# A change to a kernel

A Trainium2 kernel in Tile. Each change is traced through the code before it is run; then its result is given, and at the end why.

## The inputs

From the reference program:

~~~python
D_MODEL = 1024
BATCH = 1
SEQ = 512
DEPTH = 1
MEM_LEN = 256
N_BRANCH = 3
MIX_W = D_MODEL // 2
CONV_K = 3
SB_HEADS = 8
SB_HEAD_DIM = MIX_W // SB_HEADS
SB_BLOCK = 128
RET_HEADS = 4
RET_HEAD_DIM = MIX_W // RET_HEADS
RET_CHUNK = 128
XA_HEADS = 4
XA_HEAD_DIM = D_MODEL // XA_HEADS
D_FF = 4 * D_MODEL
ROPE_BASE = 10000.0
EPS = 1e-6
SPLIT_POINTS = tuple(MIX_W * i for i in range(1, 11))
IN_COLS = 10 * MIX_W + N_BRANCH * D_MODEL
kernel_name = "hybrid_gated_conv_stickbreak_retention_block"
_drawn_inputs = setup_inputs
def setup_inputs(seed: int = 0) -> dict:
    key = jax.random.key(seed)
    ks = jax.random.split(key, 20)
    f32 = jnp.float32
    def nrm(k, shape, scale):
        return jax.random.normal(k, shape, f32) * scale
    return {
        "x": nrm(ks[0], (BATCH, SEQ, D_MODEL), 1.0),
        "mem": nrm(ks[1], (BATCH, MEM_LEN, D_MODEL), 1.0),
        "norm_mix_g": 1.0 + nrm(ks[2], (DEPTH, D_MODEL), 0.02),
        "w_in": nrm(ks[3], (DEPTH, D_MODEL, IN_COLS), D_MODEL ** -0.5),
        "b_gate": nrm(ks[4], (DEPTH, N_BRANCH, D_MODEL), 0.02),
        "conv_w": nrm(ks[5], (DEPTH, CONV_K, MIX_W), CONV_K ** -0.5),
        "conv_b": nrm(ks[6], (DEPTH, MIX_W), 0.02),
        "ret_norm_g": 1.0 + nrm(ks[7], (DEPTH, MIX_W), 0.02),
        "w_branch": nrm(ks[8], (DEPTH, N_BRANCH, MIX_W, D_MODEL), MIX_W ** -0.5),
        "w_o": nrm(ks[9], (DEPTH, D_MODEL, D_MODEL), D_MODEL ** -0.5),
        "norm_xa_g": 1.0 + nrm(ks[10], (DEPTH, D_MODEL), 0.02),
        "norm_mem_g": 1.0 + nrm(ks[11], (DEPTH, D_MODEL), 0.02),
        "w_xq": nrm(ks[12], (DEPTH, D_MODEL, D_MODEL), D_MODEL ** -0.5),
        "w_xkv": nrm(ks[13], (DEPTH, D_MODEL, 2 * D_MODEL), D_MODEL ** -0.5),
        "w_xo": nrm(ks[14], (DEPTH, D_MODEL, D_MODEL), D_MODEL ** -0.5),
        "norm_mlp_g": 1.0 + nrm(ks[15], (DEPTH, D_MODEL), 0.02),
        "w_up": nrm(ks[16], (DEPTH, D_MODEL, D_FF), D_MODEL ** -0.5),
        "w_down": nrm(ks[17], (DEPTH, D_FF, D_MODEL), D_FF ** -0.5),
        "final_g": 1.0 + nrm(ks[18], (D_MODEL,), 0.02),
    }
def setup_inputs(seed=0):
    import zlib
    import numpy as np
    out = dict(_drawn_inputs(seed))
    spreads = {}
    factors = {'b_gate': 8.0,
     'conv_b': 5.815,
     'ret_norm_g': 8.0,
     'norm_xa_g': 8.0,
     'norm_mem_g': 8.0,
     'norm_mlp_g': 9.959,
     'final_g': 8.51}
    for name, (base, spread) in spreads.items():
        noise = np.random.default_rng([zlib.crc32(name.encode()), seed]).standard_normal(out[name].shape)
        drawn = base * np.exp(spread * noise) if base else spread * noise
        out[name] = __import__('jax').numpy.asarray(drawn.astype(out[name].dtype))
    for name, factor in factors.items():
        out[name] = (out[name] * factor).astype(out[name].dtype)
    return out
~~~

## The kernel

This version passes the check below.

~~~python
from contextlib import ExitStack
import numpy as np
import concourse.bass as bass
import concourse.tile as tile
from concourse import mybir
from concourse.masks import make_identity
from concourse._compat import with_exitstack
F32 = mybir.dt.float32
F32R = mybir.dt.float32r
AF = mybir.ActivationFunctionType
ALU = mybir.AluOpType
P = 128
T = 512
D = 1024
KT = D // P
NT = T // P
MEM = 256
W = 512
SBH, SBD = 8, 64
RH, RD = 4, 128
XH, XD = 4, 256
FF = 4096
EPS = 1e-6
CW = 1024
C_BG, C_CW, C_CB, C_RG = 0, 24, 36, 40
C_N = 44
UNITS, SCRS = 31, 12
RAWS, WBUFS, AHEAD = 3, 5, 1
@with_exitstack
def trunk_kernel(ctx: ExitStack, tc: tile.TileContext, x, mem, par, rot, dqd, kdec, g_mix, g_xa, g_mem, g_mlp,
                 g_fin, w_in, w_br, w_o, w_xq, w_xk, w_xv, w_xo, w_up, w_down, out):
    nc = tc.nc
    te, act, dve, pool = nc.tensor, nc.scalar, nc.vector, nc.gpsimd
    const = ctx.enter_context(tc.tile_pool(name="const", bufs=1))
    wpool = ctx.enter_context(tc.tile_pool(name="wpool", bufs=1))
    upool = ctx.enter_context(tc.tile_pool(name="upool", bufs=1))
    spool = ctx.enter_context(tc.tile_pool(name="spool", bufs=1))
    small = ctx.enter_context(tc.tile_pool(name="small", bufs=4))
    psum = ctx.enter_context(tc.tile_pool(name="psum", bufs=4, space=bass.MemoryType.PSUM))
    def unit(name, shape=(P, 2, 512), dt=F32R):
        return upool.tile(list(shape), dt, name=name, tag="u", bufs=UNITS)
    def scr(name, shape=(P, 512), dt=F32):
        return spool.tile(list(shape), dt, name=name, tag="s", bufs=SCRS)
    def mmps(name="mm"):
        return psum.tile([P, 512], F32, name=name, tag="mm", bufs=4)
    def atps(name="at"):
        return psum.tile([P, 512], F32, name=name, tag="at", bufs=4)
    class Split:
        def __init__(self, name, n, cols=512):
            self.per = 1024 // cols
            self.n, self.cols = n, cols
            self.h = [unit(name + "_h", (P, self.per, cols)) for _ in range(n // self.per)]
            self.l = [unit(name + "_l", (P, self.per, cols)) for _ in range(n // self.per)]
        def __call__(self, k):
            return self.h[k // self.per][:, k % self.per, :], self.l[k // self.per][:, k % self.per, :]
        def span(self, k, n, sl):
            assert k % self.per + n <= self.per
            u, o = k // self.per, k % self.per
            return self.h[u][:, o:o + n, sl], self.l[u][:, o:o + n, sl]
    ident = const.tile([P, P], F32, name="ident")
    make_identity(nc, ident)
    half = const.tile([P, 4], F32, name="half")
    pool.memset(half, -0.5)
    ones = const.tile([P, 512], F32, name="ones")
    pool.memset(ones, 1.0)
    prm = const.tile([P, C_N], F32, name="prm")
    kdt = const.tile([P, RH], F32, name="kdt")
    def load_g(g, eng=None):
        g_bc = unit("g_bc", (P, D), F32)
        (eng or act).dma_start(out=g_bc, in_=g.rearrange("(o d) -> o d", o=1).broadcast_to([P, D]))
        return g_bc
    def load_x():
        xs = [unit("x", (P, D), F32) for _ in range(NT)]
        for t in range(NT):
            act.dma_start(out=xs[t], in_=x[t * P:(t + 1) * P, :])
        return xs
    class Stream:
        def __init__(self, keys):
            self.keys = keys
            self.raw, self.parts = {}, {}
            self.nd = self.ns = 0
        def load(self, n):
            while self.nd < min(n, len(self.keys)):
                raw = wpool.tile([P, CW], F32, name="w_raw", bufs=RAWS)
                t, c = self.keys[self.nd]
                nc.sync.dma_start(out=raw, in_=t[c])
                self.raw[self.nd] = raw
                self.nd += 1
        def pump(self, i, ahead):
            while self.ns < min(len(self.keys), i + ahead):
                self.load(self.ns + RAWS)
                raw = self.raw.pop(self.ns)
                wh = wpool.tile([P, CW], F32R, name="w_hi", bufs=WBUFS)
                wl = wpool.tile([P, CW], F32R, name="w_lo", bufs=WBUFS)
                act.copy(out=wh, in_=raw)
                dve.tensor_tensor(out=wl, in0=raw, in1=wh.bitcast(F32), op=ALU.subtract)
                self.parts[self.ns] = (wh, wl)
                self.ns += 1
    plan = []
    def item(fn, *chunks):
        plan.append((chunks, fn))
    def capture(build):
        n = len(plan)
        build()
        got = plan[n:]
        del plan[n:]
        return got
    def run_plan():
        keys, index = [], {}
        for chunks, _ in plan:
            for t, c in chunks:
                k = (t.tensor.name, c)
                if k not in index:
                    index[k] = len(keys)
                    keys.append((t, c))
        st = S["stream"] = Stream(keys)
        done = 0
        for chunks, fn in plan:
            if chunks:
                ids = [index[(t.tensor.name, c)] for t, c in chunks]
                new = max(done, max(ids) + 1)
                st.pump(new, AHEAD)
                done = new
                fn(*[st.parts[i] for i in ids])
            else:
                fn()
        plan.clear()
    def split(hi, lo, src):
        act.copy(out=hi, in_=src)
        dve.tensor_tensor(out=lo, in0=src, in1=hi.bitcast(F32), op=ALU.subtract)
    def split_scaled(hi, lo, src, s):
        act.activation(out=hi, in_=src, func=AF.Copy, scale=s)
        dve.scalar_tensor_tensor(out=lo, in0=src, scalar=s, in1=hi.bitcast(F32),
                                 op0=ALU.mult, op1=ALU.subtract)
    def mm3(ps, lh, ll, rh, rl, first, last):
        te.matmul(ps, lh, rh, start=first, stop=False)
        te.matmul(ps, lh, rl, start=False, stop=False)
        te.matmul(ps, ll, rh, start=False, stop=last)
    def wv(w, a):
        return [t.rearrange("p (a b) -> p a b", a=a) for t in w]
    def proj_t(ps, w, a, sl=slice(None), nk=8, c0=0):
        wh, wl = wv(w, nk)
        for k in range(nk):
            ah, al = a(k)
            mm3(ps, wh[:, k, c0:c0 + P], wl[:, k, c0:c0 + P], ah[:, sl], al[:, sl], k == 0, k == nk - 1)
    def proj_m(ps, ws, a, t, k0, nk):
        for i, w in enumerate(ws):
            wh, wl = wv(w, 2)
            for j in range(2):
                k = k0 + 2 * i + j
                ah, al = a(k)
                sl = slice(t * P, (t + 1) * P)
                mm3(ps, ah[:, sl], al[:, sl], wh[:, j, :], wl[:, j, :], k == 0, k == nk - 1)
    def items_m(src, c0, a, done, nt=NT, tok_outer=False):
        chunks = [(src, c0 + i) for i in range(4)]
        if tok_outer:
            pss = {}
            for t in range(nt):
                def mm(*ws, t=t):
                    pss[t] = mmps()
                    proj_m(pss[t], ws, a(), t, 0, 8)
                item(mm, *chunks)
                item(lambda t=t: done(t, pss[t]))
        else:
            pss = []
            for i in range(4):
                def fn(w, i=i):
                    if i == 0:
                        pss.extend(mmps() for _ in range(nt))
                    for t in range(nt):
                        proj_m(pss[t], [w], a(), t, 2 * i, 8)
                        if i == 3:
                            done(t, pss[t])
                item(fn, chunks[i])
    def rstd_of(ms, n):
        r = small.tile([P, n], F32, name="rstd")
        pool.tensor_tensor(out=r, in0=ms, in1=half[:, :n], op=ALU.pow)
        return r
    def sumsq(src, c, ss, dst):
        cs = slice(c * 512, (c + 1) * 512)
        act.activation(out=dst[:, cs], in_=src[:, cs], func=AF.Square, accum_out=ss[:, c:c + 1])
    def norm_rstd(ss):
        ms = small.tile([P, 1], F32, name="ms")
        dve.tensor_tensor(out=ms, in0=ss[:, 0:1], in1=ss[:, 1:2], op=ALU.add)
        dve.tensor_scalar(out=ms, in0=ms, scalar1=1.0 / D, scalar2=EPS, op0=ALU.mult, op1=ALU.add)
        return rstd_of(ms, 1)
    def norm_begin(key, src):
        S["xn", key] = unit("xn", (P, D), F32)
        S["ss", key] = small.tile([P, 2], F32, name="ss", bufs=6)
        sumsq(src, 0, S["ss", key], S["xn", key])
    def norm_end(key, src, g_bc):
        xn, ss = S["xn", key], S.pop(("ss", key))
        sumsq(src, 1, ss, xn)
        r = norm_rstd(ss)
        dve.scalar_tensor_tensor(out=xn, in0=src, scalar=r, in1=g_bc, op0=ALU.mult, op1=ALU.mult)
    def norm_T(key, dst, t):
        xn = S.pop(("xn", key))
        for g in range(2):
            ps = atps()
            for k in range(4):
                c = g * 4 + k
                te.transpose(ps[:, k * P:(k + 1) * P], xn[:, c * P:(c + 1) * P], ident)
            pv = ps.rearrange("p (a b) -> p a b", a=4)
            for o in range(0, 4, dst.per):
                hi, lo = dst.span(g * 4 + o, dst.per, slice(t * P, (t + 1) * P))
                split(hi, lo, pv[:, o:o + dst.per, :])
    S = {}
    def first_loads():
        xs = S["xs"] = [unit("x", (P, D), F32) for _ in range(NT)]
        ld = lambda t: nc.sync.dma_start(out=xs[t], in_=x[t * P:(t + 1) * P, :])
        st = S["stream"]
        ld(0)
        S["g"] = load_g(g_mix, nc.sync)
        act.preload_act_table_set("natural_log_exp_and_others")
        st.load(2)
        ld(1)
        st.load(3)
        ld(2)
        ld(3)
        act.dma_start(out=prm, in_=par)
        act.dma_start(out=kdt, in_=kdec)
        S["hT"] = Split("hT", KT)
    def norm_x0(t):
        norm_begin(t, S["xs"][t])
        norm_end(t, S["xs"][t], S["g"])
    hT = lambda: S["hT"]
    item(first_loads)
    item(lambda: norm_x0(0))
    item(lambda: norm_T(0, S["hT"], 0))
    def item_t(fn, src, c, a=hT, sl=slice(None)):
        def go(w):
            ps = mmps()
            proj_t(ps[:, sl], w, a(), sl)
            fn(ps)
        item(go, (src, c))
    sec = lambda i: 4 * i
    def sv_alloc():
        S["v"] = [unit("sb_v", (P, 2, 4, 2 * SBD)) for _ in range(4)]
    def sv_done(t, ps):
        for i in range(2):
            dst = S["v"][2 * i + t // 2][:, t % 2]
            split(dst[:, :, 0:SBD], dst[:, :, SBD:2 * SBD],
                  ps[:, i * 256:(i + 1) * 256].rearrange("p (a d) -> p a d", a=4))
    item(sv_alloc)
    sv = capture(lambda: items_m(w_in, sec(5), hT, sv_done, tok_outer=True))
    for t in range(NT):
        plan.append(sv[2 * t])
        if t < NT - 1:
            item(lambda t=t: norm_x0(t + 1))
        plan.append(sv[2 * t + 1])
        if t < NT - 1:
            item(lambda t=t: norm_T(t + 1, S["hT"], t + 1))
    def sq_done(m):
        def fn(ps):
            q = S["sq", m] = unit("sb_q")
            split_scaled(q[:, 0, :], q[:, 1, :], ps, SBD ** -0.5)
        return fn
    def sk_done(m):
        def fn(ps):
            k = S["sk", m] = unit("sb_k")
            split(k[:, 0, :], k[:, 1, :], ps)
        return fn
    def diag(ap):
        pool.affine_select(out=ap, in_=ap, pattern=[[-1, P]], base=0, channel_multiplier=1,
                           compare_op=ALU.is_gt, fill=0.0)
    def sb_scores(hd, tb):
        hp, e = divmod(hd, 2)
        q, k = S["sq", hp], S["sk", hp]
        rows = slice(64 * e, 64 * e + 64)
        s = (tb + 1) * P
        tsl = slice(tb * P, s)
        z = atps("z")
        mm3(z[:, :s], q[rows, 0, tsl], q[rows, 1, tsl], k[rows, 0, :s], k[rows, 1, :s], True, True)
        e1 = scr("sb_e")
        act.activation(out=e1[:, :s], in_=z[:, :s], func=AF.Abs)
        act.activation(out=e1[:, :s], in_=e1[:, :s], func=AF.Exp, scale=-1.0)
        act.activation(out=e1[:, :s], in_=e1[:, :s], func=AF.Ln, bias=1.0)
        dve.scalar_tensor_tensor(out=e1[:, :s], in0=z[:, :s], scalar=0.0, in1=e1[:, :s],
                                 op0=ALU.max, op1=ALU.add)
        diag(e1[:, tsl])
        suf = scr("sb_suf")
        dve.tensor_tensor_scan(out=suf[:, :s][:, ::-1], data0=ones[:, :s], data1=e1[:, :s][:, ::-1],
                               initial=0.0, op0=ALU.mult, op1=ALU.add)
        dve.tensor_tensor(out=suf[:, :s], in0=z[:, :s], in1=suf[:, :s], op=ALU.subtract)
        act.activation(out=suf[:, :s], in_=suf[:, :s], func=AF.Exp)
        diag(suf[:, tsl])
        S["a", hd, tb] = suf
    def sb_transpose(hd, tb):
        a = S.pop(("a", hd, tb))
        n = tb + 1
        aps = atps("aT")
        for sb in range(n):
            te.transpose(aps[:, sb * P:(sb + 1) * P], a[:, sb * P:(sb + 1) * P], ident)
        src = aps[:, :n * P].rearrange("p (a b) -> p a b", b=P)
        if tb == 0:
            S["aT", hd, 0] = unit("sb_a0", (P, 2, 4, P))
        if tb == 2:
            S["aT", hd, 1] = [unit("sb_a1", (P, 8, P)) for _ in range(2)]
        if tb < 2:
            u = S["aT", hd, 0]
            hi, lo = u[:, 0], u[:, 1]
            o = tb
        else:
            hi, lo = S["aT", hd, 1]
            o = 3 * (tb - 2)
        split(hi[:, o:o + n, :], lo[:, o:o + n, :], src)
    def sb_out(hd, tp):
        if tp == 0:
            S["o", hd] = atps("o")
        o = S["o", hd]
        hl = S.pop(("aT", hd, tp))
        hl = [hl[:, 0], hl[:, 1]] if tp == 0 else hl
        ostart = [0, 1] if tp == 0 else [0, 3]
        nblk = 1 if tp == 0 else 3
        for sb in range(nblk + 1):
            vv = S["v"][2 * (hd // 4) + sb // 2][:, sb % 2, hd % 4, :]
            for i in range(2):
                if sb < nblk:
                    step = ostart[1] - ostart[0]
                    rhs = hl[i][:, sb:sb + step + 1:step, :]
                    dst = o[:, 2 * tp * P:(2 * tp + 2) * P]
                else:
                    rhs = hl[i][:, ostart[1] + sb, :]
                    dst = o[:, (2 * tp + 1) * P:(2 * tp + 2) * P]
                te.matmul(dst, vv, rhs, start=sb == 0 and i == 0, stop=sb == nblk and i == 1,
                          skip_group_check=True)
        if tp == 1:
            hp, e = divmod(hd, 2)
            rows = slice(64 * e, 64 * e + 64)
            if e == 0:
                S["op", hp] = scr("sb_o")
            op = S["op", hp]
            act.copy(out=op[rows, :], in_=o[64:128, :])
            dve.tensor_tensor(out=op[rows, :], in0=o[0:64, :], in1=op[rows, :], op=ALU.add)
            if e == 1:
                u = S["sb", hp] = unit("sb_out")
                split(u[:, 0, :], u[:, 1, :], op)
                del S["op", hp]
            del S["o", hd]
    def branch(name):
        return lambda: (lambda k: (S[name, k][:, 0, :], S[name, k][:, 1, :]))
    def cc_done(m):
        def fn(ps):
            S["cc"] = scr("cv_c")
            act.copy(out=S["cc"], in_=ps)
        return fn
    def ch_done(m):
        def fn(ps):
            u = S["cu"] = scr("cv_u", (P, 514))
            pool.memset(u[:, 0:2], 0.0)
            dve.tensor_tensor(out=u[:, 2:514], in0=ps, in1=S["cc"], op=ALU.mult)
        return fn
    def cb_done(m):
        def fn(ps):
            u, cv = S["cu"], S["cc"]
            w_ = lambda i: prm[:, C_CW + i * 4 + m:C_CW + i * 4 + m + 1]
            dve.tensor_scalar(out=cv, in0=u[:, 0:512], scalar1=w_(0),
                              scalar2=prm[:, C_CB + m:C_CB + m + 1], op0=ALU.mult, op1=ALU.add)
            for i in (1, 2):
                dve.scalar_tensor_tensor(out=cv, in0=u[:, i:i + 512], scalar=w_(i), in1=cv,
                                         op0=ALU.mult, op1=ALU.add)
            dve.tensor_tensor(out=cv, in0=ps, in1=cv, op=ALU.mult)
            o = S["cv", m] = unit("cv_out")
            split(o[:, 0, :], o[:, 1, :], cv)
        return fn
    def ret_tables():
        S["rot"] = unit("rot", (P, 2, 512), F32)
        S["dqd"] = unit("dqd", (P, 2, RH, P), F32)
        act.dma_start(out=S["rot"], in_=rot)
        act.dma_start(out=S["dqd"], in_=dqd)
        S["rv"] = [unit("r_v", (P, 2, 512), F32) for _ in range(2)]
    def rv_done(t, ps):
        act.copy(out=S["rv"][t // 2][:, t % 2, :], in_=ps)
    def rot_done(h, i):
        def fn(ps):
            if i == 0:
                S["rqk", h] = unit("r_qk", (P, 2, 512), F32)
            dst = S["rqk", h][:, i, :]
            sw = scr("r_sw")
            act.copy(out=sw[0:64, :], in_=ps[64:128, :])
            act.copy(out=sw[64:128, :], in_=ps[0:64, :])
            pool.tensor_tensor(out=sw, in0=sw, in1=S["rot"][:, 1, :], op=ALU.mult)
            dve.tensor_tensor(out=dst, in0=ps, in1=S["rot"][:, 0, :], op=ALU.mult)
            dve.tensor_tensor(out=dst, in0=dst, in1=sw, op=ALU.add)
        return fn
    def t_item(fn, s, m):
        item_t(fn, w_in, sec(s) + m)
    t_item(sq_done(0), 3, 0)
    t_item(sk_done(0), 4, 0)
    def sqk(m):
        t_item(sq_done(m), 3, m)
        t_item(sk_done(m), 4, m)
    def conv(m):
        t_item(cc_done(m), 1, m)
        t_item(ch_done(m), 2, m)
        t_item(cb_done(m), 0, m)
    def rqk(h):
        t_item(rot_done(h, 0), 6, h)
        t_item(rot_done(h, 1), 7, h)
    def fillers():
        sqk(1), conv(0), conv(1), conv(2), sqk(2), conv(3)
        item(ret_tables)
        rqk(0), sqk(3), rqk(1), rqk(2), rqk(3)
        items_m(w_in, sec(8), hT, rv_done, tok_outer=True)
    steps = [(hd, tb) for hd in range(SBH) for tb in range(NT)]
    fill = capture(fillers)
    def dec(i, h):
        return S["dqd"][:, i, h:h + 1, :].broadcast_to([P, NT, P])
    v4 = lambda ap: ap.rearrange("p (n i) -> p n i", n=NT)
    gam = [float(1.0 - 2.0 ** (-5.0 - h)) for h in range(RH)]
    def rg_done(h):
        def fn(ps):
            sg = S["sg", h] = scr("r_sg")
            act.activation(out=sg, in_=ps, func=AF.Sigmoid)
            dve.tensor_tensor(out=sg, in0=ps, in1=sg, op=ALU.mult)
        return fn
    def ret_a(h):
        qk = S["rqk", h]
        hs = slice(h * P, (h + 1) * P)
        sc = atps("sc")
        kt_ = atps("kt")
        for n in range(NT):
            sl = slice(n * P, (n + 1) * P)
            te.matmul(sc[:, sl], qk[:, 1, sl], qk[:, 0, sl], start=True, stop=True)
            if n < NT - 1:
                te.transpose(kt_[:, sl], qk[:, 1, sl], ident)
        scT = S["scT", h] = scr("r_sc")
        dve.tensor_tensor(out=v4(scT), in0=v4(sc), in1=dec(0, h), op=ALU.mult)
        kd = scr("r_kd")
        act.activation(out=kd[:, :3 * P], in_=kt_[:, :3 * P], func=AF.Copy, scale=kdt[:, h:h + 1])
        qd = S["qd", h] = scr("r_qd")
        pool.tensor_tensor(out=v4(qd), in0=v4(qk[:, 0, :]), in1=dec(1, h), op=ALU.mult)
        kv = atps("kv")
        for n in range(NT - 1):
            sl = slice(n * P, (n + 1) * P)
            te.matmul(kv[:, sl], kd[:, sl], S["rv"][n // 2][:, n % 2, hs], start=True, stop=True)
        st = S["st", h] = scr("r_st")
        act.copy(out=st[:, 0:P], in_=kv[:, 0:P])
        for n in range(1, NT - 1):
            sl = slice(n * P, (n + 1) * P)
            dve.scalar_tensor_tensor(out=st[:, sl], in0=st[:, (n - 1) * P:n * P], scalar=gam[h] ** P,
                                     in1=kv[:, sl], op0=ALU.mult, op1=ALU.add)
    def ret_b(h):
        hs = slice(h * P, (h + 1) * P)
        o = atps("ro")
        scT, qd, st = S.pop(("scT", h)), S.pop(("qd", h)), S.pop(("st", h))
        for n in range(NT):
            sl = slice(n * P, (n + 1) * P)
            te.matmul(o[:, sl], scT[:, sl], S["rv"][n // 2][:, n % 2, hs], start=True, stop=n == 0)
            if n > 0:
                te.matmul(o[:, sl], qd[:, sl], st[:, (n - 1) * P:n * P], start=False, stop=True)
        mv = small.tile([P, NT, 2], F32, name="r_mv")
        for n in range(NT):
            bs = small.tile([P, 6], F32, name="r_bs")
            dve.bn_stats(out=bs, in_=o[:, n * P:(n + 1) * P])
            dve.bn_aggr(out=mv[:, n, :], in_=bs)
        ve = small.tile([P, NT], F32, name="r_ve")
        dve.tensor_scalar(out=ve, in0=mv[:, :, 1], scalar1=EPS, scalar2=None, op0=ALU.add)
        rs = rstd_of(ve, NT)
        on = S["on", h] = scr("r_on")
        for n in range(NT):
            sl = slice(n * P, (n + 1) * P)
            dve.tensor_scalar(out=on[:, sl], in0=o[:, sl], scalar1=mv[:, n, 0:1],
                              scalar2=rs[:, n:n + 1], op0=ALU.subtract, op1=ALU.mult)
    def ret_c(h):
        on, sg = S.pop(("on", h)), S.pop(("sg", h))
        oT = atps("roT")
        for n in range(NT):
            sl = slice(n * P, (n + 1) * P)
            te.transpose(oT[:, sl], on[:, sl], ident)
        dve.scalar_tensor_tensor(out=sg, in0=oT, scalar=prm[:, C_RG + h:C_RG + h + 1], in1=sg,
                                 op0=ALU.mult, op1=ALU.mult)
        u = S["rt", h] = unit("rt_out")
        split(u[:, 0, :], u[:, 1, :], sg)
    def gates(n, name):
        for d in range(KT):
            def fn(wg, wb, d=d):
                ps = mmps()
                proj_t(ps, wg, hT())
                gt = scr("gt")
                bcol = C_BG + n * KT + d
                act.activation(out=gt, in_=ps, func=AF.Sigmoid, bias=prm[:, bcol:bcol + 1])
                ps2 = mmps()
                proj_t(ps2, wb, branch(name)(), nk=4, c0=(d % 2) * P)
                if n == 0 and d % 2 == 0:
                    S["mg", d // 2] = unit("mg", (P, 2, 512), F32)
                m = S["mg", d // 2][:, d % 2, :]
                if n == 0:
                    dve.tensor_tensor(out=m, in0=ps2, in1=gt, op=ALU.mult)
                else:
                    dve.tensor_tensor(out=gt, in0=ps2, in1=gt, op=ALU.mult)
                    dve.tensor_tensor(out=m, in0=m, in1=gt, op=ALU.add)
                if n == 2:
                    if d == 0:
                        S["mgs"] = Split("mgs", KT)
                    hi, lo = S["mgs"](d)
                    split(hi, lo, m)
            item(fn, (w_in, 40 + n * KT + d), (w_br, n * 4 + d // 2))
    def second():
        for h in range(RH):
            t_item(rg_done(h), 9, h)
        gates(0, "cv")
    g = capture(second)
    nfill = 0
    nafter = 0
    for i in range(len(steps) + 2):
        if i < len(steps):
            item(lambda st=steps[i]: sb_scores(*st))
        else:
            plan.append(g[nafter])
            nafter += 1
        want = min(len(fill), (i + 1) * len(fill) // len(steps) + 1)
        while nfill < want:
            plan.append(fill[nfill])
            nfill += 1
        if 1 <= i <= len(steps):
            item(lambda st=steps[i - 1]: sb_transpose(*st))
        if 2 <= i:
            hd, tb = steps[i - 2]
            if tb % 2 == 1:
                item(lambda hd=hd, tb=tb: sb_out(hd, tb // 2))
    chain = [(ret_a, 0), (ret_a, 1), (ret_b, 0), (ret_b, 1), (ret_c, 0), (ret_a, 2), (ret_c, 1),
             (ret_a, 3), (ret_b, 2), (ret_b, 3), (ret_c, 2), (ret_c, 3)]
    for it, (f, h) in zip(g[nafter:] + [None] * nafter, chain):
        if it:
            plan.append(it)
        item(lambda f=f, h=h: f(h))
    def mem_norm():
        g_bc = load_g(g_mem)
        S["mT"] = Split("mT", KT, MEM)
        for t in range(2):
            m_sb = unit("m_sb", (P, D), F32)
            act.dma_start(out=m_sb, in_=mem[t * P:(t + 1) * P, :])
            norm_begin(t, m_sb)
            norm_end(t, m_sb, g_bc)
            norm_T(t, S["mT"], t)
    gates(1, "sb")
    item(mem_norm)
    gates(2, "rt")
    def add_x(c):
        def done(t, ps):
            dst = S["x"][t][:, c * 512:(c + 1) * 512]
            dve.tensor_tensor(out=dst, in0=ps, in1=dst, op=ALU.add)
        return done
    def reload_x():
        S["x"] = load_x()
    def proj_norm(src, a, g, after):
        items_m(src, 0, a, add_x(0))
        def begin():
            S["g"] = load_g(g)
            S["hT"] = Split("hT", KT)
            for t in range(NT):
                norm_begin(t, S["x"][t])
        item(begin)
        its = capture(lambda: items_m(src, 4, a, add_x(1), tok_outer=True))
        for t in range(NT):
            plan.extend(its[2 * t:2 * t + 2])
            item(lambda t=t: norm_end(t, S["x"][t], S["g"]))
            if t > 0:
                item(lambda t=t: norm_T(t - 1, S["hT"], t - 1))
        after(lambda: item(lambda: norm_T(NT - 1, S["hT"], NT - 1)))
    item(reload_x)
    def xk_alloc():
        S["kT"] = Split("xk", KT, MEM)
        S["xv"] = Split("xv", 2, D)
    item(xk_alloc)
    def xk_done(d):
        def fn(ps):
            hi, lo = S["kT"](d)
            split(hi, lo, ps[:, :MEM])
        return fn
    def xv_done(c):
        def fn(t, ps):
            hi, lo = S["xv"](t)
            cs = slice(c * 512, (c + 1) * 512)
            split(hi[:, cs], lo[:, cs], ps)
        return fn
    def kv_proj(last_T):
        for d in range(KT):
            item_t(xk_done(d), w_xk, d, a=lambda: S["mT"], sl=slice(0, MEM))
            if d == 3:
                last_T()
        items_m(w_xv, 0, lambda: S["mT"], xv_done(0), nt=2)
    proj_norm(w_o, lambda: S["mgs"], g_xa, kv_proj)
    def xq_done(d):
        def fn(ps):
            if d == 0:
                S["xq"] = Split("xq", KT)
            hi, lo = S["xq"](d)
            split_scaled(hi, lo, ps, XD ** -0.5)
        return fn
    def xa_scores(h, tp):
        sc = atps("xsc")
        for i in range(2):
            sl = slice((2 * tp + i) * P, (2 * tp + i + 1) * P)
            for k in range(2):
                d = 2 * h + k
                qh, ql = S["xq"](d)
                mm3(sc[:, i * MEM:(i + 1) * MEM], qh[:, sl], ql[:, sl], *S["kT"](d), k == 0, k == 1)
        nmx = small.tile([P, 2], F32, name="x_mx")
        dve.tensor_reduce(out=nmx, in_=sc.rearrange("p (a b) -> p a b", a=2),
                          axis=mybir.AxisListType.X, op=ALU.max)
        dve.tensor_scalar(out=nmx, in0=nmx, scalar1=-1.0, scalar2=None, op0=ALU.mult)
        p = S["xp", h, tp] = scr("x_p")
        sm = small.tile([P, 2], F32, name="x_sm")
        for i in range(2):
            act.activation(out=p[:, i * MEM:(i + 1) * MEM], in_=sc[:, i * MEM:(i + 1) * MEM],
                           func=AF.Exp, bias=nmx[:, i:i + 1], accum_out=sm[:, i:i + 1])
        dve.reciprocal(out=sm, in_=sm)
        for i in range(2):
            dve.tensor_scalar(out=p[:, i * MEM:(i + 1) * MEM], in0=p[:, i * MEM:(i + 1) * MEM],
                              scalar1=sm[:, i:i + 1], scalar2=None, op0=ALU.mult)
    def xa_transpose(h, tp):
        p = S.pop(("xp", h, tp))
        pp = atps("xpp")
        for i in range(2):
            for k in range(2):
                te.transpose(pp[:, (k * 2 + i) * P:(k * 2 + i + 1) * P],
                             p[:, i * MEM + k * P:i * MEM + (k + 1) * P], ident)
        if tp == 0:
            S["pT", h] = [unit("xpT") for _ in range(2)]
        hi, lo = S["pT", h]
        sl = slice(tp * 2 * P, (tp + 1) * 2 * P)
        split(hi[:, :, sl], lo[:, :, sl], pp.rearrange("p (a b) -> p a b", a=2))
    def xa_out(h):
        if h == 0:
            S["xo"] = Split("xo", KT)
        ph, pl = S.pop(("pT", h))
        for d in (2 * h, 2 * h + 1):
            ps = mmps()
            cs = slice(d * P, (d + 1) * P)
            for m in range(2):
                vh, vl = S["xv"](m)
                mm3(ps, vh[:, cs], vl[:, cs], ph[:, m, :], pl[:, m, :], m == 0, m == 1)
            hi, lo = S["xo"](d)
            split(hi, lo, ps)
    xv1 = capture(lambda: items_m(w_xv, 4, lambda: S["mT"], xv_done(1), nt=2))
    for i in range(KT + 4):
        if i < KT:
            item_t(xq_done(i), w_xq, i)
        else:
            plan.append(xv1[i - KT])
        h, tp = divmod(i - 2, 2)
        if 0 <= h < XH:
            item(lambda h=h, tp=tp: xa_scores(h, tp))
        h, tp = divmod(i - 3, 2)
        if 0 <= h < XH:
            item(lambda h=h, tp=tp: xa_transpose(h, tp))
            if tp == 1 and h < 2:
                item(lambda h=h: xa_out(h))
    item(lambda: xa_out(2))
    item(lambda: xa_out(3))
    def up_done(d):
        def fn(ps):
            if d == 0:
                S["u"] = Split("u", KT)
            r = scr("relu")
            act.activation(out=r, in_=ps, func=AF.Relu)
            dve.tensor_tensor(out=r, in0=r, in1=r, op=ALU.mult)
            hi, lo = S["u"](d)
            split(hi, lo, r)
        return fn
    def first_up(last_T):
        n, pss = 4, {}
        for half_ in range(2):
            for d in range(n):
                def go(w, d=d, half_=half_):
                    if half_ == 0:
                        pss[d] = mmps()
                    sl = slice(256 * half_, 256 * half_ + 256)
                    proj_t(pss[d][:, sl], w, hT(), sl)
                    if half_ == 1:
                        up_done(d)(pss[d])
                item(go, (w_up, d))
                if half_ == 0 and d == 1:
                    last_T()
        for d in range(n, KT):
            item_t(up_done(d), w_up, d)
    proj_norm(w_xo, lambda: S["xo"], g_mlp, first_up)
    for r in range(4):
        if r > 0:
            for d in range(KT):
                item_t(up_done(d), w_up, KT * r + d)
        items_m(w_down, 8 * r, lambda: S["u"], add_x(0))
        if r < 3:
            items_m(w_down, 8 * r + 4, lambda: S["u"], add_x(1))
    def final_begin():
        S["g"] = load_g(g_fin)
        for t in range(NT):
            norm_begin(t, S["x"][t])
    def final(t):
        y, ss = S["xn", t], S["ss", t]
        sumsq(S["x"][t], 1, ss, y)
        r = norm_rstd(ss)
        for c, eng in ((0, nc.sync), (1, act)):
            cs = slice(c * 512, (c + 1) * 512)
            dve.scalar_tensor_tensor(out=y[:, cs], in0=S["x"][t][:, cs], scalar=r, in1=S["g"][:, cs],
                                     op0=ALU.mult, op1=ALU.mult)
            eng.dma_start(out=out[t * P:(t + 1) * P, cs], in_=y[:, cs])
    item(final_begin)
    its = capture(lambda: items_m(w_down, 28, lambda: S["u"], add_x(1), tok_outer=True))
    for t in range(NT):
        plan.extend(its[2 * t:2 * t + 2])
        item(lambda t=t: final(t))
    run_plan()
def _tables():
    f = np.float32
    pos = np.arange(T, dtype=f)
    inv = (f(10000.0) ** (-np.arange(0, RD, 2, dtype=f) / f(RD))).astype(f)
    ang = (pos[:, None] * inv[None, :]).astype(f).astype(np.float64)
    cos, sin = np.cos(ang).T, np.sin(ang).T
    lg = np.log1p(-np.exp2(-5.0 - np.arange(RH)))
    i = np.arange(P, dtype=np.float64)
    scale = RD ** -0.5
    rel = i[None, :] - i[:, None]
    rot, dqd, kd = np.zeros((P, 2, T)), np.zeros((P, 2, RH, P)), np.zeros((P, RH))
    rot[:, 0] = np.concatenate([cos, cos], 0)
    rot[:, 1] = np.concatenate([-sin, sin], 0)
    for h in range(RH):
        dqd[:, 0, h] = np.where(rel >= 0, np.exp(np.maximum(rel, 0) * lg[h]), 0) * scale
        dqd[:, 1, h] = np.exp((i + 1) * lg[h])[None, :]
        kd[:, h] = np.exp((P - 1 - i) * lg[h]) * scale
    return rot.astype(f), dqd.astype(f), kd.astype(f)
def _pack_t(w):
    n = w.shape[1]
    return w.reshape(KT, P, n // P, P).transpose(2, 1, 0, 3).reshape(n // P, P, CW)
def _pack_m(w):
    k, n = w.shape
    return w.reshape(k // 256, 2, P, n // 512, 512).transpose(3, 0, 2, 1, 4).reshape(-1, P, CW)
def _pack_b(w):
    n = w.shape[1]
    return w.reshape(4, P, n // 256, 256).transpose(2, 1, 0, 3).reshape(n // 256, P, CW)
def _lay_out(i):
    a = {k: np.asarray(v) for k, v in i.items()}
    w_in = a["w_in"][0]
    secs = [(_pack_m if s in (5, 8) else _pack_t)(w_in[:, s * W:(s + 1) * W]) for s in range(10)]
    col = lambda v: v.reshape(-1, P).T
    par = np.concatenate([col(a["b_gate"][0]), col(a["conv_w"][0]), col(a["conv_b"][0]),
                          col(a["ret_norm_g"][0])], axis=1)
    rot, dqd, kdec = _tables()
    xkv = a["w_xkv"][0]
    return {
        "x": a["x"][0],
        "mem": a["mem"][0],
        "par": par,
        "rot": rot,
        "dqd": dqd,
        "kdec": kdec,
        "g_mix": a["norm_mix_g"][0], "g_xa": a["norm_xa_g"][0], "g_mem": a["norm_mem_g"][0],
        "g_mlp": a["norm_mlp_g"][0], "g_fin": a["final_g"],
        "w_in": np.concatenate(secs + [_pack_t(w_in[:, 10 * W:])], axis=0),
        "w_br": np.concatenate([_pack_b(a["w_branch"][0, n]) for n in range(3)], axis=0),
        "w_o": _pack_m(a["w_o"][0]),
        "w_xq": _pack_t(a["w_xq"][0]),
        "w_xk": _pack_t(xkv[:, :D]),
        "w_xv": _pack_m(xkv[:, D:]),
        "w_xo": _pack_m(a["w_xo"][0]),
        "w_up": _pack_t(a["w_up"][0]),
        "w_down": np.concatenate([_pack_m(a["w_down"][0, r * D:(r + 1) * D]) for r in range(4)], axis=0),
    }
_INS = ["x", "mem", "par", "rot", "dqd", "kdec", "g_mix", "g_xa", "g_mem", "g_mlp", "g_fin", "w_in", "w_br", "w_o",
        "w_xq", "w_xk", "w_xv", "w_xo", "w_up", "w_down"]
_OUTS = [((T, D), "float32")]
def kernel(**inputs):
    import concourse.bacc as _bacc
    from concourse.bass_utils import run_bass_kernel_spmd as _run
    laid = _lay_out(inputs)
    nc = _bacc.Bacc("TRN2", target_bir_lowering=False, num_devices=1)
    arrays, args = {}, []
    for name in _INS:
        a = np.ascontiguousarray(laid[name])
        arrays[f"in_{name}_dram"] = a
        args.append(nc.dram_tensor(f"in_{name}_dram", a.shape, mybir.dt.from_np(a.dtype), kind="ExternalInput").ap())
    for i, (shape, dtype) in enumerate(_OUTS):
        dt = mybir.dt.from_np(np.dtype(dtype))
        args.append(nc.dram_tensor(f"out_{i}_dram", shape, dt, kind="ExternalOutput").ap())
    with tile.TileContext(nc, schedule_with_timeline_sim=True) as tc:
        trunk_kernel(tc, *args)
    r = _run(nc, [arrays], core_ids=[0])
    return r.results[0]["out_0_dram"].reshape(1, T, D)
~~~

## The check

Each version is built for the chip and then run in the instruction-level simulator with its race detector on. The run must end, and the outputs must be finite and agree with the reference within bounds. A version can fail by a data race, a semaphore race, a deadlock, NaN or inf, wrong values, a read of memory that it has not written, or a refusal by the build. The simulator fills memory that was never written with NaN and refuses most reads of bytes that still belong to an earlier tile. Tile gives a tile its slot at its first write; tiles of one tag take their slots in the order in which the code first writes them, while other ready work may be reordered; a deadlock over slots is found when the kernel is built.

## Change 1, to the kernel above

~~~diff
--- before.py
+++ after.py
@@ -24,8 +24,8 @@
 CW = 1024
 C_BG, C_CW, C_CB, C_RG = 0, 24, 36, 40
 C_N = 44
-UNITS, SCRS = 31, 12
-RAWS, WBUFS, AHEAD = 3, 5, 1
+UNITS, SCRS = 29, 10
+RAWS, WBUFS, AHEAD = 4, 5, 1
 @with_exitstack
 def trunk_kernel(ctx: ExitStack, tc: tile.TileContext, x, mem, par, rot, dqd, kdec, g_mix, g_xa, g_mem, g_mlp,
                  g_fin, w_in, w_br, w_o, w_xq, w_xk, w_xv, w_xo, w_up, w_down, out):
@@ -181,13 +181,16 @@
         act.activation(out=dst[:, cs], in_=src[:, cs], func=AF.Square, accum_out=ss[:, c:c + 1])
     def norm_rstd(ss):
         ms = small.tile([P, 1], F32, name="ms")
-        dve.tensor_tensor(out=ms, in0=ss[:, 0:1], in1=ss[:, 1:2], op=ALU.add)
-        dve.tensor_scalar(out=ms, in0=ms, scalar1=1.0 / D, scalar2=EPS, op0=ALU.mult, op1=ALU.add)
+        dve.scalar_tensor_tensor(out=ms, in0=ss[:, 1:2], scalar=1.0 / D, in1=ss[:, 0:1],
+                                 op0=ALU.mult, op1=ALU.add)
         return rstd_of(ms, 1)
     def norm_begin(key, src):
         S["xn", key] = unit("xn", (P, D), F32)
         S["ss", key] = small.tile([P, 2], F32, name="ss", bufs=6)
-        sumsq(src, 0, S["ss", key], S["xn", key])
+        ss = S["ss", key]
+        sumsq(src, 0, ss, S["xn", key])
+        dve.tensor_scalar(out=ss[:, 0:1], in0=ss[:, 0:1], scalar1=1.0 / D, scalar2=EPS,
+                          op0=ALU.mult, op1=ALU.add)
     def norm_end(key, src, g_bc):
         xn, ss = S["xn", key], S.pop(("ss", key))
         sumsq(src, 1, ss, xn)
@@ -210,11 +213,18 @@
         ld = lambda t: nc.sync.dma_start(out=xs[t], in_=x[t * P:(t + 1) * P, :])
         st = S["stream"]
         ld(0)
-        S["g"] = load_g(g_mix, nc.sync)
+        g_row = unit("g_row", (1, D), F32)
+        act.dma_start(out=g_row, in_=g_mix.rearrange("(o d) -> o d", o=1))
         act.preload_act_table_set("natural_log_exp_and_others")
-        st.load(2)
+        S["g"] = unit("g_bc", (P, D), F32)
+        for c in range(2):
+            cs = slice(c * 512, (c + 1) * 512)
+            gp = atps("gp")
+            te.matmul(gp, ones[0:1, 0:P], g_row[:, cs], start=True, stop=True)
+            act.copy(out=S["g"][:, cs], in_=gp)
+        st.load(3)
         ld(1)
-        st.load(3)
+        st.load(4)
         ld(2)
         ld(3)
         act.dma_start(out=prm, in_=par)
~~~

### Trace

1. The hunks in order.
 - Constants: tag "u" 31→29 slots, tag "s" 12→10, `w_raw` 3→4.
 - `norm_rstd`: add and scale become one `scalar_tensor_tensor` over the two `ss` columns.
 - `norm_begin`: an added DVE `tensor_scalar` rewrites `ss[:, 0:1]`.
 - `first_loads`: `g_row` (1, D) in tag "u", a K=1 fp32 matmul into two `gp` banks (tag "at"), ACT copies into `S["g"]`, and loads of 3 then 4 chunks.

2. Space. Tag "u" loses 8 KiB, "s" loses two slots and `w_raw` gains 4 KiB. The total falls, so it fits.

3. Norm arithmetic. Old: (s0+s1)/D+EPS. New: `norm_begin` leaves s0/D+EPS in column 0, then `norm_rstd` gives s1·(1/D)+column 0. Is there a caller that skips `norm_begin`? `norm_x0`, `mem_norm`, `proj_norm` and `final_begin` all call it, and each second `sumsq` writes column 1 only. ACT accumulates column 0, DVE rewrites it, DVE reads it; Tile orders tracked accesses. Same value up to rounding.

4. Broadcast of g. Stationary `ones[0:1, 0:P]` is K=1, M=128, set by `pool.memset(ones, 1.0)` earlier. Moving `g_row[:, cs]` is [1, 512] fp32, written by the DMA above on the same row. The output is [128, 512] fp32, 2 KiB, one bank. Both operands are F32 and start at partition 0. One product by 1.0 per element gives g on each partition. Both halves c=0,1 are copied to `S["g"]` before `norm_x0(0)` reads it. Nothing on partitions 1..127 of `g_row` is read. ACT reads PSUM and writes SBUF, legal.

5. Stream. `st.load(3)`, `st.load(4)` fill four raw slots. `pump` at ns=0 asks for 4, already there; at ns=1 it loads chunk 4, which needs chunk 0's slot, whose two readers were emitted in the prior trip. At the end `min(n, len)` stops it. No cycle.

6. Tag "u" in the first phases. Start: xs 4, g_row, g, xn, hT 8, v 4, under 20. During stick-breaking there are 35 fillers over 32 steps, want = (i+1)·35//32+1.
 - i=21: hT 8, v 2 (heads 4-7), cv 4, rot and dqd 2, rqk 3, sq/sk pairs 2 and 3 make 4, sb 2, head 4 a1 2, head 5 a0 1: 28.
 - i=29: want 33, so the second rv is written. hT 8, v 2, cv 4, dqd 1, rqk 4, rv 2, sq/sk 2, sb 3, a1 2, a0 1: 29. It fits exactly.
 - i=33: hT 8, v 2, cv 4, dqd 1, rqk 4, rv 2, sb 3, a1 2: 26.

7. Tag "u" after that. In the chain, ret_a frees rqk as mg and rt appear, at most 25. `mem_norm`: hT 8, mg 4, rt 4, mT 4, g 1, m_sb and xn 2: 23. `gates(2)` at d=6: hT 8, one mg, mgs 8, rt 4, mT 4: 25. First `proj_norm` at `norm_T(0)`: x 4, mgs 8, mT 4, g 1, xn 4, hT 8: 29, exact again.

8. Cross-attention. The base is x 4, mT 4 (read by `xv1` later), hT 8, kT 4, xv 4: 24. At i=4: xq pair 1 is 2, xq pair 2 is 2, pT of head 0 is 2: 30, above 29. Is this a deadlock? In code order `xa_out(0)` then adds an xo pair, 32, which is also above the old 31, so code-order counts overstate the need; work that needs no new slot may run ahead.
 - The lo half of xq pair 2 waits. `xa_transpose(0, 1)` writes pT that already has slots; the matmuls of `xa_out(0)` need only "mm" banks (xq4, d=0, d=1: three of four). They read pT last, so two slots return: 28 with the pair placed.
 - xo pair 0 brings 30. `xa_scores(1, 0)` and `(1, 1)` read the written xq pair 1 and kT's first units, and need no "u" slot. That frees 2 of xq and 2 of kT (h[0], l[0] serve d 0..3): 26.
 - pT of head 1: 28. xq pair 3 would be 30, but `xa_scores(2, *)` retires xq pair 2 and `xa_out(1)`'s matmuls retire pT. xo pair 1 then fits, and the projection of xq7 retires all 8 hT.
 - Banks "at" on the way: xpp(1,0), xpp(1,1), xsc(2,0), xsc(2,1), at most four. No tile in this chain depends on its own waiter.

9. The second `proj_norm`: x 4, xo 8, g 1, xn 4, hT 8: 25. MLP: x 4, hT 8, u 8: 20. Final: x 4, u 8, g 1, xn 4: 17.

10. Tag "s" at 10. Stick-breaking holds e, two suf, op, two conv and r_sw, about 7. Chain at `ret_a(1)`: sg 4, scT0, qd0, st0, scT1, kd1, qd1: 10; kd1 is last read by the kv matmuls before st1 is first written, so st1 takes its slot. Then `gates` d=0 wants `gt`, the eleventh. It waits for a slot. The matmuls of `ret_b(0)` read scT0, qd0 and st0 and write an "at" bank only; `on` comes after them. They need nothing from `gt`, so three slots return. The waiting sigmoid holds one "mm" bank of four. Later trips: sg, on and one head's four stay below 10.

11. `gp` uses two of four "at" banks, each released by its ACT copy, before the first `norm_T`. The added DVE op writes an `ss` column with one of six bufs in use per live key; four keys are live at most in `proj_norm`.

12. Weighing: the norm and broadcast hunks give the same values. The riskiest part is the slot supply, at exactly 29 twice, and above the count in code order at xq pair 2 and at `gt`. The closing lines are the matmuls of `xa_out(0)` and `ret_b(0)`, which release slots without needing one. The forecast is a pass, with a deadlock at build as the remaining risk.

Verdict before the run: it passes the check (chance of passing: 80 in 100).

### Result

The version passed the check.

## Why change 1 passed

A near version deadlocked:

~~~text
DeadlockException: Deadlock detected!
Tile sb_a1_1419 (needed by I-1421, InstTensorTensor from kernel.py::130) is waiting for a slot of tag 'u' of pool 'upool' (bufs=23); all of that tag's slots are held by cv_out_1040, cv_out_1316, cv_out_679, cv_out_865, dqd_1351, hT_h_103, hT_h_104, hT_h_105, hT_h_106, hT_l_107, hT_l_108, hT_l_109, hT_l_110, r_qk_1407, rot_1350, sb_a1_1418, sb_k_1141, sb_out_1058, sb_q_1107, sb_v_139, sb_v_140, sb_v_141, sb_v_142.
Tile z_1553 (needed by I-1554, InstMatmult from kernel.py::136) is waiting for a slot of tag 'at' of pool 'psum' (bufs=4); all of that tag's slots are held by aT_1414, aT_1479, aT_1535, o_1422.
[cut]
~~~

From that version to this one:

~~~diff
--- before.py
+++ after.py
@@ -25,6 +25,6 @@
 C_BG, C_CW, C_CB, C_RG = 0, 24, 36, 40
 C_N = 44
-UNITS, SCRS = 23, 12
-RAWS, WBUFS, AHEAD = 3, 5, 1
+UNITS, SCRS = 29, 10
+RAWS, WBUFS, AHEAD = 4, 5, 1
 @with_exitstack
 def trunk_kernel(ctx: ExitStack, tc: tile.TileContext, x, mem, par, rot, dqd, kdec, g_mix, g_xa, g_mem, g_mlp,
@@ -182,11 +182,14 @@
     def norm_rstd(ss):
         ms = small.tile([P, 1], F32, name="ms")
-        dve.tensor_tensor(out=ms, in0=ss[:, 0:1], in1=ss[:, 1:2], op=ALU.add)
-        dve.tensor_scalar(out=ms, in0=ms, scalar1=1.0 / D, scalar2=EPS, op0=ALU.mult, op1=ALU.add)
+        dve.scalar_tensor_tensor(out=ms, in0=ss[:, 1:2], scalar=1.0 / D, in1=ss[:, 0:1],
+                                 op0=ALU.mult, op1=ALU.add)
         return rstd_of(ms, 1)
     def norm_begin(key, src):
         S["xn", key] = unit("xn", (P, D), F32)
         S["ss", key] = small.tile([P, 2], F32, name="ss", bufs=6)
-        sumsq(src, 0, S["ss", key], S["xn", key])
+        ss = S["ss", key]
+        sumsq(src, 0, ss, S["xn", key])
+        dve.tensor_scalar(out=ss[:, 0:1], in0=ss[:, 0:1], scalar1=1.0 / D, scalar2=EPS,
+                          op0=ALU.mult, op1=ALU.add)
     def norm_end(key, src, g_bc):
         xn, ss = S["xn", key], S.pop(("ss", key))
@@ -211,9 +214,16 @@
         st = S["stream"]
         ld(0)
-        S["g"] = load_g(g_mix, nc.sync)
+        g_row = unit("g_row", (1, D), F32)
+        act.dma_start(out=g_row, in_=g_mix.rearrange("(o d) -> o d", o=1))
         act.preload_act_table_set("natural_log_exp_and_others")
-        st.load(2)
+        S["g"] = unit("g_bc", (P, D), F32)
+        for c in range(2):
+            cs = slice(c * 512, (c + 1) * 512)
+            gp = atps("gp")
+            te.matmul(gp, ones[0:1, 0:P], g_row[:, cs], start=True, stop=True)
+            act.copy(out=S["g"][:, cs], in_=gp)
+        st.load(3)
         ld(1)
-        st.load(3)
+        st.load(4)
         ld(2)
         ld(3)
~~~

The likeliest break is the supply of "u" slots, since `UNITS` is 29 here and 31 in the passing kernel. The near version has `UNITS, SCRS = 23, 12`. Its message lists 23 holders: eight hT, four cv_out, four sb_v, rot, dqd, one r_qk, one sb_q, one sb_k, one sb_out and `sb_a1_1418`. `sb_a1_1419` makes 24.

hT, cv_out, rot and dqd still have readers in later items. Two sb_v tiles wait for head 3's `sb_out`, which needs the missing a1. The four "at" banks are held too, so `z_1553` cannot start and the cycle closes. Who holds the slots and banks is in the message; which later reads keep them held comes from the code.

With `UNITS, SCRS = 29, 10`, code order reaches exactly 29 at i=29 of stick-breaking (8 hT, 2 v, 4 cv, dqd, 4 rqk, 2 rv, q and k, 3 sb, 2 a1, a0) and 28 at `norm_T(0)` of the first `proj_norm`, where the transposes of g=1 read xn of token 0 for the last time before the last four hT units are first written.

At the third xq pair code order asks for 30. Likely the pT reads in `xa_out(0)`, which need only "mm" banks, free two slots. Tag "s" at 10 is passed likewise by the matmuls of `ret_b(0)`. The norm rewrite and the ones matmul keep the same values up to rounding.

On a chip. No chip run of this version is shown, and a pass in the simulator leaves that open.

The trace in hindsight. The forecast was right. Steps 6 to 8 decided it: the 29 at i=29 and the 30 at xq pair 2 recount. The 29 at `norm_T(0)` in step 7, which step 12 repeats as "exactly 29 twice", is one too many: xn of token 0 is last read before the last four hT units are first written, so code order reaches 28 there. Step 9's 25 for the second `proj_norm` is likewise 24. Both errors are on the safe side. Step 10 is false in its last sentence, "sg, on and one head's four stay below 10": `ret_a(3)` comes before `ret_b(2)`, so heads 2 and 3 are live together. There it is two sg, three tiles each for the two heads, and `gt`, which makes 9, so its bound holds. The pass settles the open doubt whether building can get past the 30 and the eleventh "s" tile. It does not show by which release. Steps 3, 4 and 5 hold.

To carry over. When a change lowers a tag's slot count, count the live tiles at each phase's peak, and where the count exceeds the slots, look for reads that free slots without needing a new slot or a held PSUM bank.
